# A change to a kernel

A Trainium2 kernel in Tile. Each change is traced through the code before it is run; then its result is given, and at the end why.

## The inputs

From the reference program:

~~~python
D_MODEL = 1024
BATCH = 1
SEQ = 1024
DEPTH = 1
N_HEADS_DIFF = 8
HEAD_DIM_DIFF = 64
V_DIM_DIFF = 2 * HEAD_DIM_DIFF
Q_BLOCK = 128
N_HEADS_GLA = 4
KEY_DIM_GLA = D_MODEL // 2 // N_HEADS_GLA
VAL_DIM_GLA = D_MODEL // N_HEADS_GLA
GLA_RANK = 16
GLA_TAU = 16.0
GLA_CHUNK = 64
N_GROUPS = 4
EXPERTS_PER_GROUP = 8
N_EXPERTS = N_GROUPS * EXPERTS_PER_GROUP
TOP_K_IN_GROUP = 2
D_EXPERT = D_MODEL // 2
MOE_BLOCK = 128
LN_EPS = 1e-5
DEEPNORM_ALPHA = (2.0 * DEPTH) ** 0.25
DEEPNORM_BETA = (8.0 * DEPTH) ** -0.25
W_QA = N_HEADS_DIFF * 2 * HEAD_DIM_DIFF
W_KA = N_HEADS_DIFF * 2 * HEAD_DIM_DIFF
W_VA = N_HEADS_DIFF * V_DIM_DIFF
W_QB = N_HEADS_GLA * KEY_DIM_GLA
W_KB = N_HEADS_GLA * KEY_DIM_GLA
W_VB = N_HEADS_GLA * VAL_DIM_GLA
W_GB = N_HEADS_GLA * VAL_DIM_GLA
W_AB = GLA_RANK
W_GATES = 2 * D_MODEL
IN_WIDTHS = (W_QA, W_KA, W_VA, W_QB, W_KB, W_VB, W_GB, W_AB, W_GATES)
D_IN = W_QA + W_KA + W_VA + W_QB + W_KB + W_VB + W_GB + W_AB + W_GATES
~~~

The reference program's inputs, by name, type and shape:

~~~text
x: float32 [1, 1024, 1024]
c: float32 [1, 1024]
w_ada: float32 [1, 1024, 6144]
b_ada: float32 [1, 6144]
w_in: float32 [1, 1024, 8208]
b_gates: float32 [1, 2048]
w_alpha: float32 [1, 16, 512]
b_alpha: float32 [1, 512]
lambda_q1: float32 [1, 64]
lambda_k1: float32 [1, 64]
lambda_q2: float32 [1, 64]
lambda_k2: float32 [1, 64]
diff_norm_g: float32 [1, 128]
gla_norm_g: float32 [1, 256]
w_branch_a: float32 [1, 1024, 1024]
w_branch_b: float32 [1, 1024, 1024]
w_out: float32 [1, 1024, 1024]
ln1_g: float32 [1, 1024]
ln1_b: float32 [1, 1024]
w_router_g: float32 [1, 1024, 4]
b_router_g: float32 [1, 4]
w_router_e: float32 [1, 1024, 32]
b_router_e: float32 [1, 32]
w_gate_e: float32 [1, 32, 1024, 512]
w_up_e: float32 [1, 32, 1024, 512]
w_down_e: float32 [1, 32, 512, 1024]
ln2_g: float32 [1, 1024]
ln2_b: float32 [1, 1024]
~~~

## The kernel

This version passes the check below. Parts that the changes do not touch are left out, as marked.

~~~python
from contextlib import ExitStack
import numpy as np
import concourse.bass as bass
import concourse.tile as tile
from concourse import mybir
from concourse.masks import make_identity
F32 = mybir.dt.float32
F32R = mybir.dt.float32r
BF = mybir.dt.bfloat16
I32 = mybir.dt.int32
U32 = mybir.dt.uint32
AF = mybir.ActivationFunctionType
ALU = mybir.AluOpType
AX = mybir.AxisListType
PSUM = bass.MemoryType.PSUM
# ... lines 16 to 28 stand in the diff
    return bass.AP(tensor=ap1.tensor, offset=ap1.offset, ap=[[0, n]] + [list(x) for x in ap1.ap])
def rstd(nc, pool, src, mhalf, name):
    st = pool.tile([128, 2, 6], F32, tag="st_bn", name=f"st_{name}")
    for j in range(2):
        nc.vector.bn_stats(st[:, j, :], src[:, j * 512:(j + 1) * 512])
    mv = pool.tile([128, 2], F32, tag="st_mv", name=f"mv_{name}")
    nc.vector.bn_aggr(mv, st)
    nc.vector.tensor_scalar(mv[:, 1:2], mv[:, 1:2], EPS, None, op0=ALU.add)
    rs = pool.tile([128, 1], F32, tag="st_rs", name=f"rs_{name}")
    nc.gpsimd.tensor_tensor(rs, mv[:, 1:2], mhalf, op=ALU.pow)
    return mv[:, 0:1], rs
def standardize(nc, pool, src, dst, mhalf, name, act=False):
# ... lines 41 to 46 left out
    else:
        nc.vector.tensor_scalar(dst, src, mu, rs, op0=ALU.subtract, op1=ALU.mult)
class Moe:
    def __init__(self, tc, ctx, early, cst, wr, br, rows):
# ... lines 51 to 53 left out
        dram = ctx.enter_context(tc.tile_pool(name="moe_dram", bufs=1, space=DRAM))
        self.u2d = dram.tile([1024, 1024], F32, name="u2d")
        self.yd = dram.tile([(NU + NOV) * 128, 1024], F32, name="yd")
        keep = ctx.enter_context(tc.tile_pool(name="moe_keep", bufs=1, reuse_waits="tile"))
        self.keep = keep
        early = early.enter_context(tc.tile_pool(name="moe_early", bufs=1, reuse_waits="tile"))
        self.wts = keep.tile([128, 8, 2], F32, name="wts")
        self.posi = keep.tile([128, 8, 2], I32, name="posi")
        self.idx = keep.tile([128, NU + NOV], I32, name="idx")
# ... lines 63 to 70 left out
        self.idxf = keep.tile([128, NF], F32, name="idxf")
        nc.gpsimd.memset(self.idxf, 0.0)
        self.xw = keep.tile([128, 8, 5], F32, name="xw")
        self.wrs = early.tile([128, 8, 36], F32, name="wrs"); nc.scalar.dma_start(self.wrs, wr)
        self.brs = early.tile([128, 36], F32, name="brs"); nc.scalar.dma_start(self.brs, bcast(br))
        iota = lambda t, pat, base, cm: nc.gpsimd.iota(t, pattern=pat, base=base, channel_multiplier=cm,
                                                       allow_small_or_imprecise_dtypes=True)
        self.ii = keep.tile([128, 128], F32, name="ii"); iota(self.ii, [[1, 128]], 0, 0)
        self.tri = early.tile([128, 128], BF, name="tri")
        nc.gpsimd.memset(self.tri, 1.0)
        nc.gpsimd.affine_select(self.tri, self.tri, pattern=[[1, 128]], base=0, channel_multiplier=-1,
                                compare_op=ALU.is_gt, fill=0.0)
        self.onesb = early.tile([128, 128], BF, name="onesb"); nc.gpsimd.memset(self.onesb, 1.0)
        self.tokid = keep.tile([128, 8], F32, name="tokid"); iota(self.tokid, [[128, 8]], 0, 1)
        self.dg = keep.tile([128, 4], F32, name="dg"); iota(self.dg, [[-1, 4]], 4, 0)
        self.de = keep.tile([128, 32], F32, name="de"); iota(self.de, [[-1, 32]], 32, 0)
        self.th8 = keep.tile([128, 8], F32, name="th8"); iota(self.th8, [[128, 8]], 0, 0)
        self.on32 = keep.tile([128, 32], F32, name="on32"); nc.gpsimd.memset(self.on32, 1.0)
# ... lines 89 to 95 stand in the diff
        for u in range(NOV):
            self.nc.sync.dma_start(self.yd[(NU + u) * 128:(NU + u + 1) * 128, :].rearrange("p (c d) -> p c d", d=256),
                                   zero.unsqueeze(1).to_broadcast([128, 4, 256]))
    def route(self, i0, i1, lgt, pr, pps):
        nc = self.nc
        V = nc.vector
        n = i1 - i0
        w = slice(i0, i1)
        def t(k, nm, dt=F32):
            return pr.tile([128, n, k], dt, tag=f"r_{nm}", name=f"r_{nm}{i0}", bufs=1)
        def each(a, k):
            return a.to_broadcast([128, n, k])
        def firstmax(vals, k, desc, nm, o):
            m, c = t(1, "m" + nm), t(k, "c" + nm)
            V.tensor_reduce(m, vals, axis=AX.X, op=ALU.max)
# ... lines 111 to 115 left out
            f = t(1, "f" + nm)
            V.tensor_reduce(f, c, axis=AX.X, op=ALU.max)
            V.tensor_tensor(o, c, each(f, k), op=ALU.is_equal)
            return m
        L = lgt[:, w]
        go = t(4, "go")
        gm = firstmax(L[:, :, 0:4], 4, self.dg, "g", go)
        V.tensor_scalar(go, go, 1.0, 1e30, op0=ALU.subtract, op1=ALU.mult)
# ... lines 124 to 131 left out
        V.tensor_tensor(A, o1, o2, op=ALU.add)
        pA = pps.tile([128, n + 1, 32], F32, tag="tr", name=f"pA{i0}")
# ... lines 134 to 140 left out
        V.tensor_tensor(self.xw[:, w, 0:4], L[:, :, 0:4], each(gm, 4), op=ALU.subtract)
        V.tensor_tensor(self.xw[:, w, 4:5], m2, m1, op=ALU.subtract)
    def forced(self, i0, i1, pr, pps):
        nc = self.nc
        V = nc.vector
        pf = pps.tile([128, NF], F32, tag="tr", name=f"pf{i0}")
        n = i1 - i0
        tk = pr.tile([128, n, NF], F32, tag="r_tk", name=f"r_tk{i0}")
        V.tensor_tensor(tk, self.o1[:, i0:i1, 0:NF], self.o2[:, i0:i1, 0:NF], op=ALU.add)
        V.tensor_tensor(tk, tk, self.tokid[:, i0:i1].unsqueeze(2).to_broadcast([128, n, NF]), op=ALU.mult)
        for e in range(NF):
# ... lines 152 to 155 left out
        V.tensor_tensor(self.idxf, pf, self.idxf, op=ALU.add)
        if i1 == 8:
            V.tensor_copy(self.idx[:, 0:NF], self.idxf)
    def weights(self, pr):
        nc = self.nc
        V = nc.vector
# ... lines 162 to 164 left out
        V.tensor_reduce(gs, xw[:, :, 0:4], axis=AX.X, op=ALU.add)
        ed = xw[:, :, 4]
        V.scalar_tensor_tensor(gs, ed, 1.0, gs, op0=ALU.add, op1=ALU.mult)
        V.reciprocal(self.wts[:, :, 0], gs)
        V.tensor_tensor(self.wts[:, :, 1], self.wts[:, :, 0], ed, op=ALU.mult)
    def place(self, p1, pr, pps):
        nc = self.nc
        V = nc.vector
        def t(shape, name, dt=F32):
# ... lines 174 to 176 left out
            r = pr.tile([128, n], dt, tag="hL" if n <= 512 else "xL", name=name, bufs=2 if n <= 512 else 3)
# ... lines 178 to 180 left out
        V.scalar_tensor_tensor(key, cnt, 32.0, self.de, op0=ALU.mult, op1=ALU.add)
        ks = key[:, NF:32]
        big = t([128, NS, NS], "bigc")
        V.tensor_tensor(big, ks.unsqueeze(1).to_broadcast([128, NS, NS]), ks.unsqueeze(2).to_broadcast([128, NS, NS]), op=ALU.is_gt)
        er = t([128, NS], "er")
        V.tensor_reduce(er, big, axis=AX.X, op=ALU.add)
        eqc = t([128, NS, NS], "eqc")
        iN = ii[:, 0:NS]
        V.tensor_tensor(eqc, er.unsqueeze(1).to_broadcast([128, NS, NS]),
                        iN.unsqueeze(2).to_broadcast([128, NS, NS]), op=ALU.is_equal)
        V.tensor_tensor(eqc, eqc, iN.unsqueeze(1).to_broadcast([128, NS, NS]), op=ALU.mult)
        eid = t([128, NS], "eid")
        V.tensor_reduce(eid, eqc, axis=AX.X, op=ALU.add)
        V.tensor_scalar(self.eidi[:, NF:32], eid[0:1, :], float(NF), None, op0=ALU.add)
        cap, base = t([128, 32], "cap"), t([128, 32], "base")
        V.memset(cap, 128.0)
# ... lines 197 to 209 stand in the diff
        exm = t([128, 32, 8], "exm")
        V.tensor_tensor(exm, ex.unsqueeze(2).to_broadcast([128, 32, 8]),
                        self.th8.unsqueeze(1).to_broadcast([128, 32, 8]), op=ALU.is_gt)
        nov = t([128, 32], "nov")
        V.tensor_reduce(nov, exm, axis=AX.X, op=ALU.add)
        ovc = t([128, 32], "ovc")
        V.tensor_tensor_scan(ovc, self.on32, nov, 0.0, op0=ALU.mult, op1=ALU.add)
        ob = t([128, 32], "ob")
        V.tensor_tensor(ob, ovc, nov, op=ALU.subtract)
        V.tensor_scalar(ob, ob, 128.0, float(NU * 128), op0=ALU.mult, op1=ALU.add)
        V.tensor_tensor(ob, ob, cap, op=ALU.subtract)
        V.tensor_tensor(ob, ob, base, op=ALU.subtract)
        P_ = t([128, 8, 32], "P_")
        b8 = lambda a: a.unsqueeze(1).to_broadcast([128, 8, 32])
        V.tensor_tensor(P_, self.rank, b8(cap), op=ALU.is_ge)
        V.tensor_tensor(P_, P_, b8(ob), op=ALU.mult)
        V.tensor_tensor(P_, P_, self.rank, op=ALU.add)
        V.tensor_tensor(P_, P_, b8(base), op=ALU.add)
        pos = t([128, 8, 2], "pos")
        pm = t([128, 8, 32], "pm")
        for j, o in enumerate((self.o1, self.o2)):
            V.tensor_tensor(pm, P_, o, op=ALU.mult)
            V.tensor_reduce(pos[:, :, j], pm, axis=AX.X, op=ALU.add)
        V.tensor_copy(self.posi, pos)
        blk, off = t([128, 8, 2], "blk", I32), t([128, 8, 2], "off", I32)
        V.tensor_scalar(blk, self.posi, 7, None, op0=ALU.logical_shift_right)
        V.tensor_scalar(off, self.posi, 127, None, op0=ALU.bitwise_and)
# ... lines 237 to 239 left out
        W = NU + NOV
# ... lines 241 to 245 left out
        ptb = pps.tile([128, W], F32, tag="tr", name="ptb")
        for h in range(2):
            oh = pr.tile([128, 8, 128], F32, tag="xH", name=f"oh{h}", bufs=3)
# ... lines 249 to 252 left out
        V.tensor_copy(self.idx[:, NF:], ptb[:, NF:])
# ... lines 254 to 258 left out
        V.tensor_reduce(ove, ovx, axis=AX.X, op=ALU.add)
        V.tensor_scalar(ove, ove, 31.0, None, op0=ALU.min)
        V.tensor_copy(self.ovei, ove[0:1, :])
    def experts(self, wg, wu, wd, g2d, out, ln2_g, ln2_b, x1d):
        tc, nc = self.tc, self.nc
        V, S = nc.vector, nc.scalar
        ident, mhalf = self.cst["ident"], self.cst["mhalf"]
        idx, yd, u2d = self.idx, self.yd, self.u2d
        MM = nc.tensor.matmul
        wx, wp = ExitStack(), ExitStack()
        wr_ = ExitStack()
        praw = wr_.enter_context(tc.tile_pool(name="raw", bufs=1, reuse_waits="tile"))
        n_raw = 0
        phl = wx.enter_context(tc.tile_pool(name="hl", bufs=3, reuse_waits="tile", side="right"))
        def load(e, which, nm, pool=None, halves=(0, 1), fixed={}):
            src, n = ((wg, 512), (wu, 512), (wd, 1024))[which]
            res = []
            for q in halves:
                nonlocal n_raw
                if q in fixed:
                    raw = fixed[q]
                else:
                    tag, n_raw = "raw" if pool else f"raw{n_raw % NRAW}", n_raw + 1
                    raw = (pool or praw).tile([128, 2048], F32, tag=tag, name=f"raw{nm}_{which}{q}")
                s = src[e:e + 1] if isinstance(e, int) else src[bass.DynSlice(e, 1)]
                nc.sync.dma_start(raw, s[:, q].rearrange("o p n -> p (o n)"))
                res.append((raw, n))
            return res
        def split(half, pool=None):
            raw, n = half
            H = (pool or phl).tile([128, 2048], F32R, tag="wH", name="wH")
            L = (pool or phl).tile([128, 2048], F32R, tag="wL", name="wL")
            for g in range(2):
                s = slice(g * 1024, (g + 1) * 1024)
# ... lines 293 to 304 stand in the diff
        pgu = wp.enter_context(tc.tile_pool(name="pgu", bufs=4, space=PSUM, reuse_waits="tile"))
        py = wp.enter_context(tc.tile_pool(name="py", bufs=2, space=PSUM, reuse_waits="tile"))
        ptr = wp.enter_context(tc.tile_pool(name="ptr", bufs=2, space=PSUM, reuse_waits="tile"))
        g2 = pc.tile([128, 1024], F32, name="g2")
        g2h = pc.tile([128, 512], F32, name="g2h")
        g2q = pc.tile([128, 256], F32, name="g2q")
        def g2_loads():
            nc.gpsimd.dma_start(g2, bcast(g2d))
            for c in range(2):
                nc.gpsimd.dma_start(g2h[c * 64:c * 64 + 64], bcast(g2d[c * 512:c * 512 + 512], 64))
            for c in range(4):
                nc.gpsimd.dma_start(g2q[c * 32:c * 32 + 32], bcast(g2d[c * 256:c * 256 + 256], 32))
        def gather(ixcol, nm):
            xg = px.tile([128, 1024], F32, tag="xg", name=f"xg{nm}")
            self.last_gather = nc.gpsimd.indirect_dma_start(out=xg, out_offset=None, in_=u2d,
                                         in_offset=bass.IndirectOffsetOnAxis(ap=ixcol, axis=0),
                                         bounds_check=1023, oob_is_err=False)
            return xg
        def x_T(xg, nm):
            for h in range(2):
                pt = ptr.tile([128, 4, 128], F32, tag="tr", name=f"tr{nm}_{h}")
                for k in range(4):
                    nc.tensor.transpose(pt[:, k, :], xg[:, (h * 4 + k) * 128:(h * 4 + k + 1) * 128], ident)
                yield slice(h * 4, h * 4 + 4), pt
        def x_hl(u, xg=None):
            if xg is None:
                xg = gather(idx[:, u:u + 1] if isinstance(u, int) else u, f"u{u}" if isinstance(u, int) else "ov")
            H = px.tile([128, 8, 128], F32R, tag="xH", name="xH", bufs=3)
            L = px.tile([128, 8, 128], F32R, tag="xL", name="xL", bufs=3)
            for s, pt in x_T(xg, f"u{u}" if isinstance(u, int) else "ov"):
                S.copy(H[:, s, :], pt)
                V.tensor_tensor(L[:, s, :], pt, H[:, s, :].bitcast(F32), op=ALU.subtract)
            return H, L
        def x_small(u, xg=None):
            if xg is None:
                xg = gather(idx[:, u:u + 1], f"u{u}")
            T = pxs.tile([128, 8, 128], F32, tag="xT", name=f"xT{u}")
# ... lines 342 to 352 stand in the diff
            w = split(half(0, 0), pool)
            yield
            ps = [[None] * n, [None] * n]
            hs = []
            order = ((0, 0), (0, 1), (1, 0), (1, 1), (2, 0))
            for j, (m, q) in enumerate(order[:4]):
                after = split(half(*order[j + 1]), pool)
# ... lines 360 to 395 stand in the diff
            for m_ in range(2):
                p = pgu.tile([128, 512], F32, tag="gu", name="pf")
                for q, (r, n) in enumerate(raws[m_]):
                    for k in range(4):
                        MM(p, T[:, q * 4 + k, :], r[:, k * 512:k * 512 + 512], start=q + k == 0, stop=q + k == 4)
                ps.append(p)
            h = px.tile([128, 512], F32, tag="sg", name="hf", bufs=4)
            S.activation(h, ps[0], AF.Silu)
            V.tensor_tensor(h, ps[1], h, op=ALU.mult)
            pt = ptr.tile([128, 4, 128], F32, tag="tr", name="trf")
            for k in range(4):
                nc.tensor.transpose(pt[:, k, :], h[:, k * 128:(k + 1) * 128], ident)
            hT = px.tile([128, 4, 128], F32, tag="hH", name="hTf")
            S.copy(hT, pt)
            d = raws[2]
            ys = px.tile([128, 1024], F32, tag="ys", name="ysf")
            for c in range(2):
                yp = py.tile([128, 512], F32, tag="y", name="ypf")
                for k in range(4):
                    o = (k % 2) * 1024 + c * 512
                    MM(yp, hT[:, k, :], d[k // 2][0][:, o:o + 512], start=k == 0, stop=k == 3)
                V.tensor_tensor(ys[:, c * 512:c * 512 + 512], yp, g2[:, c * 512:c * 512 + 512], op=ALU.mult)
            nc.gpsimd.dma_start(ydst, ys)
        def small64(r, half, xs, c0, p0):
            T = xs()
            yield
            ps = pgu.tile([128, 512], F32, tag="gu", name=f"ps{r}")
            for k in range(8):
                if k % 4 == 0:
                    a, b = half(0, k // 4)[0], half(1, k // 4)[0]
                x = T[:, k, c0:c0 + 64]
                s = slice((k % 4) * 512, (k % 4) * 512 + 512)
# ... lines 428 to 431 left out
            sg = px.tile([128, 512], F32, tag="sg", name=f"sg{r}", bufs=4)
            S.activation(sg[64:128, :], ps[0:64, :], AF.Silu)
            h = px.tile([64, 512], F32, tag="sg", name=f"h{r}", bufs=4)
            V.tensor_tensor(h, ps[64:128, :], sg[64:128, :], op=ALU.mult)
            pt = ptr.tile([128, 4, 64], F32, tag="tr", name=f"trh{r}")
            for k in range(4):
                nc.tensor.transpose(pt[:, k, :], h[:, k * 128:(k + 1) * 128], ident[0:64, 0:64])
            hT = px.tile([128, 4, 64], F32, tag="hH", name=f"hT{r}")
            V.tensor_copy(hT, pt)
            yield
            d = [half(2, 0), half(2, 1)]
            yp = pgu.tile([128, 512], F32, tag="gu", name=f"yp{r}")
            for k in range(4):
                for c in range(2):
                    o = (k % 2) * 1024 + c * 512
                    MM(yp[c * 64:c * 64 + 64, :], hT[:, k, :], d[k // 2][0][:, o:o + 512], start=k == 0, stop=k == 3)
            ys = px.tile([128, 512], F32, tag="ys", name=f"ys{r}")
            V.tensor_tensor(ys, yp, g2h, op=ALU.mult)
            for c in range(2):
                nc.gpsimd.dma_start(yd[p0:p0 + 64, c * 512:c * 512 + 512], ys[c * 64:c * 64 + 64, :])
            yield
        def small32(r, half, xs, c0, p0, st=nc.gpsimd):
            T = xs()
            yield
            ps = pgu.tile([128, 256], F32, tag="gu", name=f"ps{r}")
            for k in range(8):
                if k % 4 == 0:
                    ab = half(0, k // 4)[0], half(1, k // 4)[0]
                x = T[:, k, c0:c0 + 32]
# ... lines 461 to 465 left out
            sg = px.tile([128, 256], F32, tag="sg", name=f"sg{r}", bufs=4)
            S.activation(sg[64:128, :], ps[0:64, :], AF.Silu)
            h = px.tile([64, 256], F32, tag="sg", name=f"h{r}", bufs=4)
            V.tensor_tensor(h, ps[64:128, :], sg[64:128, :], op=ALU.mult)
            pt = ptr.tile([128, 2, 64], F32, tag="tr", name=f"trh{r}")
            for k in range(2):
                nc.tensor.transpose(pt[:, k, :], h[:, k * 128:(k + 1) * 128], ident[0:64, 0:64])
            hT = px.tile([128, 2, 64], F32, tag="hH", name=f"hT{r}")
            V.tensor_copy(hT, pt)
            yield
            d = [half(2, 0), half(2, 1)]
            yp = pgu.tile([128, 256], F32, tag="gu", name=f"yp{r}")
            for k in range(4):
                hk = hT[:, k % 2, (k // 2) * 32:(k // 2) * 32 + 32]
                for c in range(4):
                    o = (k % 2) * 1024 + c * 256
                    MM(yp[c * 32:c * 32 + 32, :], hk, d[k // 2][0][:, o:o + 256], start=k == 0, stop=k == 3)
            ys = px.tile([128, 256], F32, tag="ys", name=f"ys{r}")
            V.tensor_tensor(ys, yp, g2q, op=ALU.mult)
# ... lines 485 to 506 stand in the diff
            if after:
# ... lines 508 to 527 stand in the diff
                if cur is None:
                    cur = placed(r)
                    next(cur)
                for j in range(steps):
                    if j == steps - 1 and n + 1 < len(rs):
                        ahead = placed(rs[n + 1])
                        next(ahead)
                    next(cur)
# ... lines 536 to 551 stand in the diff
            rows = phl.tile([128, 2, 1024], F32, tag="wH", name="l2")
            for j, src in enumerate((ln2_g, ln2_b)):
                nc.sync.dma_start(rows[:, j], bcast(src))
                l2.append(rows[:, j])
            for i in range(0, 4, 2):
                t = phl.tile([128, 2, 1024], F32, tag="wL", name=f"x1f{i}")
                nc.sync.dma_start(t, x1d[i * 128:(i + 2) * 128, :].rearrange("(c p) d -> p c d", p=128))
                xts[i], xts[i + 1] = t[:, 0], t[:, 1]
        for r in (NS - 3, NS - 2):
            whole_of(placed(r))
        whole_of(placed(NS - 1, last_loads, st=nc.scalar))
        lg, lb = l2
        wr_.close()
        self.weights(pc)
        dg = []
        for j in range(2):
            t = pxs.tile([128, 8, 128], F32, tag="xT", name=f"dg{j}")
            for i in range(8):
                V.tensor_scalar(t[:, i, :], ident, self.wts[:, i, j:j + 1], None, op0=ALU.mult)
            dg.append(t)
# ... lines 572 to 574 left out
        with tc.For_i(0, n_ov, 1) as it:
            e = nc.sync.value_load(self.ovei[0:1, bass.DynSlice(it, 1)], min_val=0, max_val=31)
            ixc = px.tile([128, 1], I32, tag="ixc", name="ixc")
            nc.sync.dma_start(ixc, idx[:, bass.DynSlice(it + NU, 1)])
            whole_of(big(lambda m, q: load(e, m, "ov", prov, halves=(q,))[0], lambda: [x_hl(ixc)],
                [yd.rearrange("(u p) d -> u p d", p=128)[bass.DynSlice(it + NU, 1)].rearrange("o p d -> p (o d)")], st=nc.sync, pool=prov))
# ... lines 581 to 584 left out
        ys = {}
        def y_rows(i):
            ys[i] = []
            for j in range(2):
                y = pf.tile([128, 1024], F32, tag=f"y{j}", name=f"y{j}_{i}", bufs=6)
                nc.gpsimd.indirect_dma_start(out=y, out_offset=None, in_=yd,
                                             in_offset=bass.IndirectOffsetOnAxis(ap=self.posi[:, i, j:j + 1], axis=0),
                                             bounds_check=(NU + NOV) * 128 - 1, oob_is_err=False)
                ys[i].append(y)
        pf2 = fin.enter_context(tc.tile_pool(name="finp", bufs=4, space=PSUM, reuse_waits="tile"))
        order = (4, 5, 6, 7, 0, 1, 2, 3)
        for n, i in enumerate(order):
            for m in order[n:n + 4] if n == 0 else order[n + 3:n + 4]:
                y_rows(m)
            y0, y1 = ys[i]
            ps = pf2.tile([128, 1024], F32, tag="ps", name=f"fs{i}")
            sm = pf.tile([128, 4], F32, tag="sm", name=f"sm{i}")
            terms = [(dg[0][:, i, :], y0), (dg[1][:, i, :], y1)]
            if i > 3:
                terms.insert(0, (ident, xts[i]))
            for k, (w, y) in enumerate(terms):
                for c in range(2):
                    s = slice(c * 512, c * 512 + 512)
                    MM(ps[:, s], w, y[:, s], start=k == 0, stop=y is y1)
# ... lines 609 to 623 left out
def mixer(tc, A, cst, x1d, rowsd, moe, keep):
    nc = tc.nc
    V, S, PE, G = nc.vector, nc.scalar, nc.tensor, nc.gpsimd
    MM = PE.matmul
    ident, mhalf = cst["ident"], cst["mhalf"]
    mctx = ExitStack()
    dram = mctx.enter_context(tc.tile_pool(name="mx_dram", bufs=1, space=DRAM))
# ... lines 631 to 640 left out
    ps_tr = mctx.enter_context(tc.tile_pool(name="ps_tr", bufs=1, space=PSUM, reuse_waits="tile"))
    ps_pv = mctx.enter_context(tc.tile_pool(name="ps_pv", bufs=1, space=PSUM, reuse_waits="tile"))
    pc = mctx.enter_context(tc.tile_pool(name="mxc", bufs=1, reuse_waits="tile"))
    cc = pc.tile([128, 8], F32, name="cc"); S.dma_start(cc, A["c_col"])
    ones = pc.tile([128, 128], F32, name="ones"); V.memset(ones, 1.0)
    onesr = pc.tile([128, 128], F32R, name="onesr"); V.tensor_copy(onesr, ones)
    colb = pc.tile([128, 48], F32, name="colb"); S.dma_start(colb, A["b_ada_col"])
    cond = pc.tile([128, 8], F32, name="cond")
    V.tensor_scalar(cond, cc, -1.0, 85.0, op0=ALU.mult, op1=ALU.min)
    S.activation(cond, cond, AF.Exp)
    V.tensor_scalar(cond, cond, 1.0, None, op0=ALU.add)
    V.reciprocal(cond, cond)
    V.tensor_tensor(cond, cond, cc, op=ALU.mult)
# ... lines 654 to 658 left out
    def split(raw, H, L):
        S.copy(H, raw)
        V.tensor_tensor(L, raw, H.bitcast(F32), op=ALU.subtract)
    wlast = [None]
    def wchunk(src, nm):
        raw = pw.tile([128, 8, 128], F32, tag="wr", name=f"wr_{nm}", bufs=3)
        wlast[0] = nc.sync.dma_start(raw, src)
        H = pw.tile([128, 8, 128], F32R, tag="wH", name=f"wH_{nm}", bufs=2)
        L = pw.tile([128, 8, 128], F32R, tag="wL", name=f"wL_{nm}", bufs=2)
        split(raw, H, L)
        return H, L
    def projT(ps, w, half):
        H, L = w
        s = slice(half * 512, half * 512 + 512)
# ... lines 673 to 676 left out
    st = ExitStack()
    pa = st.enter_context(tc.tile_pool(name="start", bufs=2, reuse_waits="tile"))
    p1 = st.enter_context(tc.tile_pool(name="start1", bufs=1, reuse_waits="tile"))
    xs, was = [], []
    def wa_load(k):
        wa = pa.tile([128, 8, 2, 128], F32, tag="wa", name=f"wa{k}", bufs=3)
        nc.sync.dma_start(wa, A["w_ada_sc"][k])
        was.append(wa)
    def x_load(i):
        xn = p1.tile([128, 1024], F32, tag=f"xn{i}", name=f"xn{i}")
        nc.sync.dma_start(xn, A["x"][i * 128:(i + 1) * 128, :])
        xs.append(xn)
# ... lines 689 to 692 left out
    for i in range(8):
        xlast = standardize(nc, pa, xs[i], xs[i], mhalf, f"x{i}", act=True)
# ... lines 695 to 699 left out
        raw = pw.tile([128, 512], F32, tag="wr", name=f"wvr{c}_{k}", bufs=3)
        wlast[0] = nc.sync.dma_start(raw, A["wv"][c, :, k, :])
        split(raw, wv[c][k][:, 0, :], wv[c][k][:, 1, :])
    def mmv(ps, c, k, i):
        t = slice(i * 128, i * 128 + 128)
# ... lines 705 to 707 left out
    def v_evac(ps, c, i):
        if c >= 2:
            o = pa.tile([128, 512], F32, tag="veH", name=f"ve{c}_{i}")
            S.copy(o, ps)
# ... lines 712 to 714 left out
        H = pa.tile([128, 512], F32R, tag="veH", name=f"veH{c}_{i}")
        L = pa.tile([128, 512], F32R, tag="veL", name=f"veL{c}_{i}")
        split(ps, H, L)
        for T, D in ((H, vdH), (L, vdL)):
            nc.gpsimd.dma_start(D[c * 4:c * 4 + 4, :, i, :].rearrange("h p d -> p h d"),
                              T.rearrange("p (h d) -> p h d", d=128))
# ... lines 721 to 727 left out
    def ada_row(m):
        j, c = divmod(m, 2)
# ... lines 730 to 744 left out
    def u_cols(k):
        pad = ps_pv.tile([128, 2], F32, tag="pv", name=f"pad{k}")
        for m in range(2):
            if k in accs:
                MM(pad[:, m:m + 1], accs[k][:, m, :], ones[:, 0:1], start=True, stop=True)
                continue
# ... lines 751 to 753 left out
        with tc.issue_after(xlast.ins):
# ... lines 755 to 757 left out
        for h in range(2):
            pt = ps_tr.tile([128, 512], F32, tag="tr", name=f"ptx{k}_{h}")
            for i in range(4):
                PE.transpose(pt[:, i * 128:i * 128 + 128], xs[h * 4 + i][:, k * 128:k * 128 + 128], ident)
            s = slice(h * 512, h * 512 + 512)
            S.activation(u32[:, s], pt, AF.Identity, bias=shc[:, 0:1], scale=shc[:, 1:2])
        split(u32, uH[k], uL[k])
    wv_load(0, 0)
    for k in range(9):
        if k < 8:
            if k < 7:
                wa_load(k + 1)
                if k >= KP:
                    with tc.issue_after(xlast.ins):
# ... lines 772 to 777 left out
    gatb = pc.tile([128, 16], F32, name="gatb"); S.dma_start(gatb, A["b_gates_col"])
    albb = pc.tile([128, 4], F32, name="albb"); S.dma_start(albb, A["b_alpha_col"])
    dgc = pc.tile([128, 1], F32, name="dgc"); S.dma_start(dgc, A["diff_g_col"])
    ggc = pc.tile([128, 2], F32, name="ggc"); S.dma_start(ggc, A["gla_g_col"])
# ... lines 782 to 788 left out
    V.tensor_reduce(ls, lpr, axis=AX.X, op=ALU.add)
# ... lines 790 to 792 left out
    V.tensor_scalar(lam, lam, 0.2, None, op0=ALU.add)
    lab = pc.tile([128, 1], F32, name="lab")
    V.tensor_scalar(lab, lam, -1.0, None, op0=ALU.mult)
    V.tensor_tensor(lab, lab, lam, op=ALU.max)
    V.tensor_scalar(lab, lab, 1.0, None, op0=ALU.max)
    V.tensor_scalar(lab.bitcast(U32), lab.bitcast(U32), 0x7F800000, None, op0=ALU.bitwise_and)
# ... lines 799 to 805 left out
    V.tensor_scalar(sthr, sig, FMAX, sig, op0=ALU.mult, op1=ALU.mult)
    seps = pc.tile([128, 1], F32, name="seps")
    V.tensor_scalar(seps, sig, EPS, sig, op0=ALU.mult, op1=ALU.mult)
    V.tensor_scalar(dgc, dgc, 0.8, None, op0=ALU.mult)
# ... lines 810 to 813 left out
        ps = ps_pj.tile([128, 512], F32, tag="pj", name=f"v0_{i}")
# ... lines 815 to 833 left out
    at = ExitStack()
    pb = at.enter_context(tc.tile_pool(name="att", bufs=2, reuse_waits="tile"))
    p1 = at.enter_context(tc.tile_pool(name="att1", bufs=1, reuse_waits="tile"))
    def gates(n):
        w = wchunk(A["wgt"][n], f"g{n}")
        for half in range(2):
# ... lines 840 to 847 left out
        for half in range(2):
# ... lines 849 to 859 left out
        for half in range(2):
# ... lines 861 to 874 left out
        for half in range(2):
# ... lines 876 to 879 left out
        for half in range(2):
# ... lines 881 to 884 left out
    def head(h, B, SQ, SK, kL):
# ... lines 886 to 890 left out
        for P in range(4):
            at_ = []
            for i in (2 * P, 2 * P + 1):
# ... lines 894 to 896 left out
                for c in range(2):
# ... lines 898 to 905 left out
                    nm = pb.tile([128, 1], F32, tag="nm", name=f"nm{h}_{i}{c}", bufs=4)
# ... lines 907 to 916 left out
            nk = 2 * P + 2
            for g in range(P + 1):
                pt = ps_tr.tile([128, 512], F32, tag="tr", name=f"pta{h}_{P}{g}")
                last = g == P
                w = 384 if last else 512
                for kk in range(2):
                    kb = 2 * g + kk
                    for qi in range(2):
                        if last and kk == 1 and qi == 0:
                            continue
                        c0 = 256 if (last and kk == 1) else kk * 256 + qi * 128
# ... lines 928 to 941 left out
        for half in range(2):
# ... lines 943 to 968 left out
    nh = 8
# ... lines 970 to 972 left out
        V.tensor_scalar(B0, B0, 0.5, None, op0=ALU.mult)
# ... lines 974 to 986 left out
    p1 = gl.enter_context(tc.tile_pool(name="gla1", bufs=1, reuse_waits="tile"))
# ... lines 988 to 993 left out
    for half in range(2):
        s = slice(half * 512, half * 512 + 512)
        ps = ps_pj.tile([32, 512], F32, tag="pj", name=f"ab{half}")
# ... lines 997 to 1005 left out
    V.tensor_scalar(si, si, 31, None, op0=ALU.bitwise_and)
# ... lines 1007 to 1010 left out
    V.tensor_scalar(df, df, 0.0, None, op0=ALU.is_ge)
    for hs in lev:
        a_ = p1.tile([128, 32], F32, tag="ma", name=f"ma{hs}")
        b_ = p1.tile([128, 32], F32, tag="mb", name=f"mb{hs}")
        V.tensor_scalar(a_, xf, float(hs), None, op0=ALU.is_ge)
        V.tensor_scalar(b_, xf, float(2 * hs if hs else 1), None, op0=ALU.is_lt)
        V.tensor_tensor(a_, a_, b_, op=ALU.mult)
        V.tensor_tensor(a_, a_, df, op=ALU.mult)
# ... lines 1019 to 1023 left out
        for half in range(2):
# ... lines 1025 to 1038 left out
    def gcore(h, qT, kT, cum, vb):
        def fresh(tag, bufs=1):
# ... lines 1041 to 1046 left out
        for li, hs in enumerate((64, 32) + lev):
# ... lines 1048 to 1064 left out
                p = ps_tr.tile([64, 8, 64], F32, tag="tr", name=f"p64_{h}")
# ... lines 1066 to 1069 left out
                p = ps_tr.tile([128, 8, 32], F32, tag="tr", name=f"p32_{h}")
# ... lines 1071 to 1089 left out
        S.activation(kh, kh, AF.Exp, scale=1.0 / 16)
        V.tensor_tensor(kh, kh, kT, op=ALU.mult)
        S.activation(qh, cum, AF.Exp, scale=1.0 / 16)
        V.tensor_tensor(qh, qh, qT, op=ALU.mult)
# ... lines 1094 to 1096 left out
        for g in range(2):
            pt = ps_tr.tile([128, 4, 128], F32, tag="tr", name=f"ptk{h}_{g}")
# ... lines 1099 to 1103 left out
        st = None
        for c in range(8):
# ... lines 1106 to 1114 left out
            if c < 7:
                pu = ps_tr.tile([128, 256], F32, tag="tr", name=f"pu{h}_{c}")
                MM(pu, khn[:, c, :], vb[:, c, :], start=True, stop=True)
                sn = pg.tile([128, 256], F32, tag="st", name=f"st{h}_{c}")
# ... lines 1119 to 1122 left out
                st = sn
        for half in range(2):
# ... lines 1125 to 1143 left out
        for half in range(2):
# ... lines 1145 to 1162 left out
    p1 = br.enter_context(tc.tile_pool(name="br1", bufs=1, reuse_waits="tile", side="right"))
    pt_ = br.enter_context(tc.tile_pool(name="brt", bufs=2, reuse_waits="tile"))
    pd = br.enter_context(tc.tile_pool(name="br", bufs=1, reuse_waits="tile"))
    po = br.enter_context(tc.tile_pool(name="outp", bufs=2, reuse_waits="tile"))
# ... lines 1167 to 1194 left out
        H, L = wchunk(A[src][n], f"{src}{n}_{half}")
        ps = ps_pj.tile([128, 512], F32, tag="pj", name=f"{src}{n}_{half}")
# ... lines 1197 to 1203 left out
        V.tensor_tensor(g, ps, g, op=ALU.mult)
        return g
    def branches(half, a_, ga, b_, between={}):
# ... lines 1207 to 1214 left out
    rows = {}
# ... lines 1216 to 1218 left out
    def row_loads():
        for n, src in (("g1", rowsd[3]), ("l1g", A["ln1_g"]), ("l1b", A["ln1_b"]), ("sc2", rowsd[1]), ("sh2", rowsd[0])):
            rows[n] = po.tile([128, 1024], F32, name=n, bufs=1)
# ... lines 1222 to 1240 left out
        S.activation(junk, src, AF.Square, bias=nmu, accum_out=sm[:, 0:1])
        V.scalar_tensor_tensor(tmp, src, nmu, g, op0=ALU.add, op1=ALU.mult)
# ... lines 1243 to 1252 left out
        pc4 = ps_tr.tile([128, 4, 36], F32, tag="tr", name="prc")
# ... lines 1254 to 1261 left out
    def out_tile(i):
# ... lines 1263 to 1265 left out
        for h in range(2):
            pool, tag = (ps_pj, "pj") if i > 3 else ((ps_tr, "tr"), (ps_pv, "pv"))[h]
            pt = pool.tile([128, 4, 128], F32, tag=tag, name=f"put{i}_{h}")
# ... lines 1269 to 1305 left out
            H = pw.tile([128, 2, 512], F32R, tag="wH", name=f"woH{c}{k}", bufs=2)
            L = pw.tile([128, 2, 512], F32R, tag="wL", name=f"woL{c}{k}", bufs=2)
# ... lines 1308 to 1332 left out
    ps = {}
# ... lines 1334 to 1377 left out
def whole(tc, A, out):
    nc = tc.nc
    with ExitStack() as ctx:
# ... lines 1381 to 1383 left out
        ident = p.tile([128, 128], F32, name="ident")
# ... lines 1385 to 1390 left out
        early = ExitStack()
# ... lines 1392 to 1395 left out
def kernel(**inputs):
    import concourse.bacc as _bacc
    from concourse.bass_utils import run_bass_kernel_spmd as _run
    ins = layout(inputs)
# ... lines 1400 to 1410 left out
~~~

## The check

Each version is built for the chip and then run in the instruction-level simulator with its race detector on. The run must end, and the outputs must be finite and agree with the reference within bounds. A version can fail by a data race, a semaphore race, a deadlock, NaN or inf, wrong values, a read of memory that it has not written, or a refusal by the build. The simulator fills memory that was never written with NaN and refuses most reads of bytes that still belong to an earlier tile. Tile gives a tile its slot at its first write; tiles of one tag take their slots in the order in which the code first writes them, while other ready work may be reordered; a deadlock over slots is found when the kernel is built.

## Change 1, to the kernel above

~~~diff
--- before.py
+++ after.py
@@ -16,13 +16,17 @@
 DRAM = bass.MemoryType.DRAM
 ALPHA = 2.0 ** 0.25
 EPS = 1e-5
-NF, N256, N128, N64 = 2, 6, 10, 20
+NF, N256, N192, N128, N64 = 1, 4, 6, 8, 19
 NS = 32 - NF
-U256 = NF
-U128 = U256 + 2 * N256
-U64 = U128 + N128 - N256
-U32_ = U64 + (N64 - N128) // 2
-NU = U32_ + -(-(NS - N64) // 4)
+STEPS = ((N256, 64), (N192, 64), (N128, 64), (N64, 32))
+def place_rows(r):
+    base, n = NF * 128 + 256 * r, 256
+    for k, w in STEPS:
+        base -= w * max(r - k, 0)
+        n -= w if r >= k else 0
+    return base, n
+END = place_rows(NS)[0]
+NU = -(-END // 128)
 NOV = 24
 NRAW = 8
 def bcast(ap1, n=128):
@@ -89,7 +93,7 @@
     def zero_rows(self):
         zero = self.o1.rearrange("p a b -> p (a b)")
         self.nc.gpsimd.memset(zero, 0.0)
-        end = U32_ * 128 + 32 * (NS - N64)
+        end = END
         if end < NU * 128:
             self.nc.sync.dma_start(self.yd[end:NU * 128, :].rearrange("p (c d) -> p c d", d=256),
                                    zero[0:NU * 128 - end].unsqueeze(1).to_broadcast([NU * 128 - end, 4, 256]))
@@ -197,13 +201,12 @@
         V.tensor_scalar(base, ii[:, 0:32], 128.0, None, op0=ALU.mult)
         cs, bs = cap[:, NF:32], base[:, NF:32]
         g, d = t([128, NS], "g"), t([128, NS], "d")
-        V.tensor_scalar(cs, er, float(N256), 128.0, op0=ALU.is_lt, op1=ALU.mult)
-        V.tensor_scalar(bs, er, 256.0, float(U256 * 128), op0=ALU.mult, op1=ALU.add)
-        for n, w in ((N256, 128.0), (N128, 64.0), (N64, 32.0)):
+        V.memset(cs, 32.0)
+        V.tensor_scalar(bs, er, 256.0, float(NF * 128), op0=ALU.mult, op1=ALU.add)
+        for n, w in STEPS:
             V.tensor_scalar(d, er, -float(n), 0.0, op0=ALU.add, op1=ALU.max)
-            V.scalar_tensor_tensor(bs, d, -w, bs, op0=ALU.mult, op1=ALU.add)
-        for n, w in ((N128, 64.0), (N64, 32.0), (32.0, 32.0)):
-            V.tensor_scalar(g, er, float(n), w, op0=ALU.is_lt, op1=ALU.mult)
+            V.scalar_tensor_tensor(bs, d, -float(w), bs, op0=ALU.mult, op1=ALU.add)
+            V.tensor_scalar(g, er, float(n), float(w), op0=ALU.is_lt, op1=ALU.mult)
             V.tensor_tensor(cs, cs, g, op=ALU.add)
         ex = t([128, 32], "ex")
         V.tensor_tensor(ex, cnt, cap, op=ALU.subtract)
@@ -293,12 +296,9 @@
                 S.copy(H[:, s], raw[:, s])
                 V.tensor_tensor(L[:, s], raw[:, s], H[:, s].bitcast(F32), op=ALU.subtract)
             return [(H[:, k * n:(k + 1) * n], L[:, k * n:(k + 1) * n]) for k in range(2048 // n)]
-        sp = [phl.tile([128, 2048], F32, tag=t, name=f"rawf0s{j}") for j, t in enumerate(("wL", "wH", "wH"))]
+        sp = [phl.tile([128, 2048], F32, tag=t, name=f"rawf0s{j}") for j, t in enumerate(("wL", "wH"))]
         f0 = [load(0, 0, "f0"), load(0, 1, "f0")]
-        f1 = [load(1, 0, "f1"), load(1, 1, "f1")]
         f0.append(load(0, 2, "f0", fixed={0: sp[1], 1: sp[0]}))
-        f1.append(load(1, 2, "f1", fixed={0: sp[2]}))
-        early = [f0, f1]
         px = wx.enter_context(tc.tile_pool(name="px", bufs=2, reuse_waits="tile", side="right"))
         pxs = wx.enter_context(tc.tile_pool(name="pxs", bufs=2, reuse_waits="tile", side="right"))
         pc = wx.enter_context(tc.tile_pool(name="pxc", bufs=1, reuse_waits="tile", side="right"))
@@ -342,11 +342,25 @@
             for s, pt in x_T(xg, f"u{u}"):
                 V.tensor_copy(T[:, s, :], pt)
             return T
-        def mm3(ps, xh, xl, w, k0, nk, s=slice(0, 512)):
+        def x_pair(u):
+            xg = gather(idx[:, u:u + 1], f"u{u}")
+            T = [px.tile([128, 8, 128], F32R, tag=t, name="x2", bufs=3) for t in ("xH", "xL")]
+            for s, pt in x_T(xg, f"u{u}"):
+                for j in range(2):
+                    p = pt[:, :, j * 64:j * 64 + 64]
+                    S.copy(T[j][:, s, 0:64], p)
+                    V.tensor_tensor(T[j][:, s, 64:128], p, T[j][:, s, 0:64].bitcast(F32), op=ALU.subtract)
+            return T
+        def mm3(ps, x, w, k0, nk, s=slice(0, 512)):
             for k, (wh, wl) in enumerate(w, k0):
-                MM(ps, xh[:, k, :], wh[:, s], start=k == 0, stop=False)
-                MM(ps, xl[:, k, :], wh[:, s], start=False, stop=False)
-                MM(ps, xh[:, k, :], wl[:, s], start=False, stop=k == nk - 1)
+                terms = ((x[0], wh), (x[1], wh), (x[0], wl)) if len(x) == 2 else ((x[0], wh), (x[0], wl))
+                for j, (a, b) in enumerate(terms):
+                    MM(ps, a[:, k, :], b[:, s], start=k + j == 0, stop=k == nk - 1 and b is wl)
+        def halves(ps, nm, tag, bufs):
+            t = px.tile([64, 512], F32, tag=tag, name=nm, bufs=bufs)
+            S.copy(t, ps[64:128])
+            V.tensor_tensor(t, ps[0:64], t, op=ALU.add)
+            return t
         def big(half, xs, ydst, st=nc.gpsimd, pool=None):
             X = xs()
             n = len(X)
@@ -360,36 +374,53 @@
                 for u in range(n):
                     if q == 0:
                         ps[m][u] = pgu.tile([128, 512], F32, tag="gu", name=("pg", "pu")[m])
-                    mm3(ps[m][u], *X[u], w, q * 4, 8)
+                    mm3(ps[m][u], X[u], w, q * 4, 8)
                 w = after
                 if (m, q) == (0, 1):
                     for u in range(n):
-                        sg = px.tile([128, 512], F32, tag="sg", name="sg", bufs=4)
-                        S.activation(sg, ps[0][u], AF.Silu)
+                        if len(X[u]) == 1:
+                            sg = halves(ps[0][u], "sgh", "sg", 4)
+                            S.activation(sg, sg, AF.Silu)
+                        else:
+                            sg = px.tile([128, 512], F32, tag="sg", name="sg", bufs=4)
+                            S.activation(sg, ps[0][u], AF.Silu)
                         hs.append(sg)
                 if j < 3:
                     yield
             w += split(half(2, 1), pool)
             hT = []
             for u in range(n):
-                V.tensor_tensor(hs[u], ps[1][u], hs[u], op=ALU.mult)
-                H = px.tile([128, 4, 128], F32R, tag="hH", name="hH")
-                L = px.tile([128, 4, 128], F32R, tag="hL", name="hL")
-                pt = ptr.tile([128, 4, 128], F32, tag="tr", name="trh")
+                if len(X[u]) == 1:
+                    t = halves(ps[1][u], "uph", "ys", 2)
+                    V.tensor_tensor(hs[u], t, hs[u], op=ALU.mult)
+                    T = px.tile([128, 4, 128], F32R, tag="hH", name="h2")
+                    H, L = T[:, :, 0:64], T[:, :, 64:128]
+                    hT.append((T,))
+                    m = 64
+                else:
+                    V.tensor_tensor(hs[u], ps[1][u], hs[u], op=ALU.mult)
+                    H = px.tile([128, 4, 128], F32R, tag="hH", name="hH")
+                    L = px.tile([128, 4, 128], F32R, tag="hL", name="hL")
+                    hT.append((H, L))
+                    m = 128
+                pt = ptr.tile([128, 4, m], F32, tag="tr", name="trh")
                 for k in range(4):
-                    nc.tensor.transpose(pt[:, k, :], hs[u][:, k * 128:(k + 1) * 128], ident)
+                    nc.tensor.transpose(pt[:, k, :], hs[u][:, k * 128:(k + 1) * 128], ident[0:m, 0:m])
                 S.copy(H, pt)
                 V.tensor_tensor(L, pt, H.bitcast(F32), op=ALU.subtract)
-                hT.append((H, L))
             yield
             for u in range(n):
                 ys = px.tile([128, 1024], F32, tag="ys", name="ys")
                 for c in range(2):
                     s = slice(c * 512, c * 512 + 512)
                     yp = py.tile([128, 512], F32, tag="y", name="yp")
-                    mm3(yp, *hT[u], w, 0, 4, s)
-                    V.tensor_tensor(ys[:, s], yp, g2[:, s], op=ALU.mult)
-                st.dma_start(ydst[u], ys)
+                    mm3(yp, hT[u], w, 0, 4, s)
+                    if len(X[u]) == 1:
+                        t = halves(yp, "yh", "sg", 4)
+                        V.tensor_tensor(ys[0:64, s], t, g2[0:64, s], op=ALU.mult)
+                    else:
+                        V.tensor_tensor(ys[:, s], yp, g2[:, s], op=ALU.mult)
+                st.dma_start(ydst[u], ys if len(X[u]) == 2 else ys[0:64])
             yield
         def full32(raws, T, ydst):
             ps = []
@@ -485,22 +516,16 @@
             for c in range(4):
                 st.dma_start(yd[p0:p0 + 32, c * 256:c * 256 + 256], ys[c * 32:c * 32 + 32, :])
             yield
-        def rows_of(u):
-            return yd[u * 128:(u + 1) * 128, :]
-        xgf = [gather(idx[:, e:e + 1], f"u{e}") for e in range(NF)]
         def whole_of(gen):
             for _ in gen:
                 pass
-        for e in range(NF):
-            if e == 0:
-                T0 = x_small(e, xgf[e])
-                with tc.issue_after(self.last_gather.ins):
-                    g2_loads()
-                full32(early[e], T0, rows_of(e))
-                self.place(pc, px, ptr)
-            else:
-                whole_of(big(lambda m, q: early[e][m][q], lambda: [x_hl(e, xgf[e])], [rows_of(e)]))
-        TS = {}
+        xg0 = gather(idx[:, 0:1], "u0")
+        T0 = x_small(0, xg0)
+        with tc.issue_after(self.last_gather.ins):
+            g2_loads()
+        full32(f0, T0, yd[0:128, :])
+        self.place(pc, px, ptr)
+        TS, TX = {}, {}
         def placed(r, after=None, **kw):
             e = nc.sync.value_load(self.eidi[0:1, NF + r:NF + r + 1], min_val=0, max_val=31)
             half = lambda m, q: load(e, m, f"r{r}", halves=(q,))[0]
@@ -508,20 +533,31 @@
                 got = {(m, q): half(m, q) for m, q in ((0, 0), (1, 0), (0, 1), (1, 1), (2, 0), (2, 1))}
                 half = lambda m, q: got[m, q]
                 after()
-            if r < N128:
-                us = [U256 + 2 * r, U256 + 2 * r + 1] if r < N256 else [U128 + r - N256]
-                return big(half, lambda: [x_hl(u) for u in us], [rows_of(u) for u in us])
-            if r < N64:
-                n, (u, q) = 64, divmod(r - N128, 2)
-                u += U64
-            else:
-                n, (u, q) = 32, divmod(r - N64, 4)
-                u += U32_
-            def rows():
-                if u not in TS:
-                    TS[u] = x_small(u)
-                return TS[u]
-            return (small64 if n == 64 else small32)(r, half, rows, q * n, u * 128 + q * n, **kw)
+            p0, n = place_rows(r)
+            if n <= 64:
+                u, c0 = divmod(p0, 128)
+                def rows():
+                    if (u, n) not in TS:
+                        TS[u, n] = x_small(u)
+                    return TS[u, n]
+                return (small64 if n == 64 else small32)(r, half, rows, c0, p0, **kw)
+            units = []
+            while n:
+                m = 64 if n == 64 or p0 % 128 else 128
+                units.append((p0, m))
+                p0, n = p0 + m, n - m
+            def xs():
+                res = []
+                for p, m in units:
+                    u = p // 128
+                    if m == 128:
+                        res.append(x_hl(u))
+                        continue
+                    if u not in TX:
+                        TX[u] = x_pair(u)
+                    res.append((TX[u][p % 128 // 64],))
+                return res
+            return big(half, xs, [yd[p:p + m, :] for p, m in units])
         def chain(rs, steps):
             cur = None
             for n, r in enumerate(rs):
@@ -536,16 +572,21 @@
                     yield
                 if n + 1 < len(rs):
                     cur = ahead
-        heavy, light = [], []
-        for n in range(max(N256, N128 - N256)):
-            heavy += [r for r in (n, N256 + n) if r < (N256, N128)[r >= N256]]
+        heavy = list(range(N128))
+        light = []
         for n in range(max(N64 - N128, NS - 3 - N64)):
             light += [r for r in (N128 + n,) if r < N64] + [r for r in (N64 + n,) if r < NS - 3]
-        streams = [chain(heavy, 5), chain(light, 3)]
-        while streams:
-            for g in list(streams):
-                if next(g, streams) is streams:
-                    streams.remove(g)
+        nh, nl = 5 * len(heavy), 3 * len(light)
+        hc, lc = chain(heavy, 5), chain(light, 3)
+        done = 0
+        for j in range(nh):
+            next(hc)
+            while done < nl and done * nh < (j + 1) * nl:
+                next(lc)
+                done += 1
+        for g in (hc, lc):
+            for _ in g:
+                pass
         xts = dict(self.x1)
         l2 = []
         def last_loads():
~~~

### Trace

1. The diff, hunk by hunk.
 - Constants: NF=1, steps 4/6/8/19, `place_rows`, `END`, `NU`.
 - `zero_rows`: `end = END`.
 - `place`: `cs`, `bs` from `STEPS`.
 - Early loads: two `sp` tiles (tags wL, wH); f1 is gone.
 - `x_pair` (tags xH, xL), a new `mm3`, and `halves` (tags sg, ys).
 - `big`: a 64-row branch using sg, ys, hH, tr, y.
 - Driver: only expert 0 forced; `TS` keyed by (u, n); `TX`; `units`.
 - Interleave: 40 heavy steps paced against light steps.

2. Rows. r=0 gives (128, 256); r=3 gives (896, 256); r=4 gives 128+1024 = (1152, 192); r=5 gives 1408-64 = (1344, 192); r=6 gives (1536, 128); r=7 gives (1664, 128); r=8 gives (1792, 64); r=18 gives (2432, 64); r=19 gives (2496, 32); r=30 gives (2848, 32). END=2880 and NU=23. Each base equals the previous base plus its n, so there are no gaps or overlaps. `zero_rows` fills 2880..2943, 64 partitions of a 256-wide source, in bounds.

3. Does the device agree? `cs` is 32 plus 64, 64, 64, 32 under `is_lt` on 4, 6, 8, 19: rank 0 has 256, rank 4 has 192, rank 6 has 128, rank 8 has 64, rank 19 has 32. `bs` starts at 256·er+128 and subtracts w·max(er-n, 0), the formula of `place_rows`. `V.memset(cs, 32.0)` follows `V.memset(cap, 128.0)`, so expert 0 keeps cap 128, base 0.

4. Do 24 overflow blocks still suffice? Ranks 8 to 30 each cost one block at 65 assignments. Since ranks are sorted, all 31 experts then need 65, or 2015 of 2048: 23 blocks, with 33 left for expert 0. Giving expert 0 129 leaves 1919, hence 29 experts at 65, or 21+1 blocks. The bound holds.

5. Shapes with NS=31: `big` and `eqc` have 961 elements, inside the 1024 of tag xL. `idx` and `ptb` have 47 columns. `forced` fills `pf` one expert at a time, so NF=1 only shortens its loop. Lines 152-155 and 249-252 are left out; `oh` is F32.

6. Expert 0 weights: f0 takes raw0..raw3, then `fixed={0: sp[1], 1: sp[0]}` supplies both down halves. Both are read by `full32(f0, ...)`. No `sp[2]` or `early[e]` remains in printed code. `xg0` reads `idx[:, 0:1]`, written in `forced` at i1==8.

7. Units. r=4: (1152,128), then (1280,64). r=5: 1344%128=64 gives (1344,64), then (1408,128). Both 64-pieces are unit 10; `p % 128 // 64` gives 0 and 1. `x_pair(10)` is built at r=4 and reused at r=5. Every value of `T[j]` is written: columns 0:64 high, 64:128 low, for all eight k through both `s` slices, as F32R.

8. Arithmetic of the pair. With x=(T,), partitions 0..63 receive xh·wh + xh·wl and 64..127 receive xl·wh + xl·wl. `start=k + j == 0` fires once; `stop` fires at k==nk-1 with `b is wl`, the last term in either list. One start per bank follows the Trainium skill's PSUM page on `first_mm`. `halves` adds the two blocks before Silu and before the multiply, so nonlinear operations see full sums. The down projection stacks `h2` the same way.

9. Operand legality. `S.copy(t, ps[64:128])` goes from PSUM partition 64 to SBUF 0. The following `V.tensor_tensor(t, ps[0:64], t, ...)` has only one PSUM input, which the Trainium skill's PSUM page requires. ScalarE's read and VectorE's read of that bank are ordered through `t`. The transpose uses a [64,128] input and `ident[0:64, 0:64]` into [128,64]. `ys[0:64]` alone is written and stored for 64-row units. No unwritten bytes are read.

10. Slots xH/xL (3 each). xL order: L9, T1, L11, L12, L13. T1 lives until r=5's gate and up matmuls; L12 takes L9's slot and L13 comes after r=5. xH order H9, T0, H11, H12, H13 is likewise free in time.

11. Step counts. `big` yields six times: the initial `next` plus five. Eight heavy experts give 40; the light list is 8..18 and 19..27, 20 experts, giving 60. One of the light yields must lie in left-out lines, since chain asks for 3 steps after the start. Light runs 2, 1, 2, 1 steps per heavy step.

12. Could two light steps between heavy steps 4 and 5 deadlock? Suppose they are the hT step and the ys step. Light hT waits for an hH slot, both held by heavy. Light ys precedes heavy ys in tag ys. Heavy step 5 for u=0 needs yp c=0 and c=1: py has two slots, so both matmul groups run before any ys is written. hH[0] is then free, light hT proceeds, light ys is written, and heavy ys follows. Two consecutive light steps hold only one hT step, so a single slot is enough.

13. For r=4 the new sg use has the order hs0, hs1, light sg, light h, yh. hs0 and hs1 are released by step 4's transposes, so yh finds a slot among four without light finishing. `uph` in tag ys is read by the multiply in step 4 itself; the two ys slots before it belong to stores earlier in the code. If light hT sits before step 4, heavy's second hH waits for light yp. That yp needs a gu slot, and the ps[0] slots are already released by Silu or `halves`. No cycle closes.

14. xT has two slots. First writes: 14, (19,32), 15, 20, 16, 17, 21, 18, (19,64), 22. When (19,64) is wanted, unit 21 is still needed by r=28, but unit 18 ended with r=17, so one slot is free. A strict rotation would pick 21's slot, but slots come from a free pool. The old list met the same shape, with unit 24 held until r=27 while unit 22 was loaded. Unit 20 ends with r=24 before r=14's unit 17. Keying by (u, n) keeps unit 19 from being held across both streams.

15. `TS` columns: r=19 and r=20 read c0=64 and 96 of unit 19, r=18 reads c0=0; r=29 and r=30 read unit 22. All within 128. The overflow loop passes `x_hl(ixc)`, length 2, so its path is the old one. SBUF growth: idx shrinks and new tiles sit in existing tags at existing sizes.

16. Weighing. No fault is found in placement, arithmetic, operands or initialisation. The riskiest access is heavy ys behind light ys while hH is full, closed by `py` with `bufs=2` letting `mm3(yp, hT[u], w, 0, 4, s)` run for both c. What remains is scheduler behaviour over slots and the left-out lines. The forecast is a pass, with deadlock the main alternative.

Verdict before the run: it passes the check (chance of passing: 77 in 100).

### Result

The version passed the check. It also gave the right result on a Trainium2 chip.

## Why change 1 passed

A near version deadlocked:

~~~text
DeadlockException: Deadlock detected!
Tile xT20_13662 (needed by I-13668, InstTensorCopy from kernel.py::343) is waiting for a slot of tag 'xT' of pool 'pxs' (bufs=2); all of that tag's slots are held by xT15_13396, xT19_12840.
Tile xgu16_14214 (needed by I-14217, InstDMACopy from kernel.py::319) is waiting for a slot of tag 'xg' of pool 'px' (bufs=2); all of that tag's slots are held by xgu7_14013, xgu8_14033.
Tile rawr11_00_13883 (needed by I-13884, InstDMACopy from kernel.py::287) is waiting for a slot of tag 'raw0' of pool 'raw' (bufs=1); all of that tag's slots are held by rawr21_00_13727.
[cut]
~~~

From that version to this one:

~~~diff
--- before.py
+++ after.py
@@ -538,7 +538,7 @@
                 u, c0 = divmod(p0, 128)
                 def rows():
-                    if u not in TS:
-                        TS[u] = x_small(u)
-                    return TS[u]
+                    if (u, n) not in TS:
+                        TS[u, n] = x_small(u)
+                    return TS[u, n]
                 return (small64 if n == 64 else small32)(r, half, rows, c0, p0, **kw)
             units = []
~~~

The tightest place is tag `xT`, with two slots. The rows of ranks 18, 19 and 20 (2432 to 2559) share unit 19, yet the light list runs 8, 19, 9, 20, 10, 21, 11, …, 17, 18. `TS[u, n] = x_small(u)` gives rank 18 its own copy, so the (19, 32) tile ends with rank 20. When rank 21 needs unit 20, only unit 15 still holds a slot.

The near version stores `TS[u]`, so the tile made for rank 19 must live until rank 18, the last of the light list. At rank 21 both slots are taken: the message names `xT20_13662` waiting on `xT15_13396` and `xT19_12840`. Unit 15's last reader is rank 11, behind rank 21. The message adds that `rawr11_00_13883` waits for `raw0`, held by `rawr21_00_13727`. Rank 21's matmuls need both that weight tile and `xT20`, so the cycle closes: xT20, xT15, rank 11, raw0, rank 21, xT20. The `xgu16` wait is likely a consequence.

The deciding rule, from the message and the code: a tile holds its slot until its last reader, and, where no other slot of the tag comes free, a reader that itself waits for a slot held by the user of the waiting tile (here rank 11, through `raw0`) can never free it. Standing later in the code is not enough alone, since ready work may be reordered. Later requests also fit: unit 18 ends with rank 17 before (19, 64), while unit 21 waits for rank 28.

The trace in hindsight. The forecast was right. Step 14 decided it: "Keying by (u, n) keeps unit 19 from being held across both streams", and its list of ten first writes recounts correctly. Step 4 is false: "Ranks 8 to 30 each cost one block at 65 assignments" holds for 8 to 18; 19 to 30 have `cs` 32 and cost one at 33. Then 19·65 + 12·33 = 1631 gives 23 blocks, and 417 left for expert 0 add three: 26 against `NOV = 24`, so "The bound holds" fails by these counts (not run). The pass settles the slot doubts of steps 10 and 12 to 14 for this build, not step 4. Step 11 rested on left-out lines for the light yield.

To carry over. When a layout change lets one cached tile serve experts from two interleaved groups, list that tag's first writes and last readers in issue order, and check that every request finds a slot whose last reader comes before it.
